# A change to a kernel

A Trainium2 kernel in Tile. Each change is traced through the code before it is run; then its result is given, and at the end why.

## The inputs

From the reference program:

~~~python
D_MODEL = 1024
BATCH = 1
SEQ = 256
DEPTH = 1
ATTN_HEADS = 6
ATTN_HEAD_DIM = 64
ATTN_WIDTH = ATTN_HEADS * ATTN_HEAD_DIM
MOBA_BLOCK = 256
MOBA_TOPK = 3
MOBA_QUERY_CHUNK = 64
SSD_HEADS = 6
SSD_HEAD_DIM = 64
SSD_WIDTH = SSD_HEADS * SSD_HEAD_DIM
SSD_GROUPS = 2
SSD_STATE = 128
SSD_CONV = 4
SSD_CHUNK = 128
XBC_WIDTH = SSD_WIDTH + 2 * SSD_GROUPS * SSD_STATE
POOL_WINDOWS = (2, 4, 8, 16)
POOL_GROUPS = len(POOL_WINDOWS)
POOL_GROUP_DIM = 64
POOL_WIDTH = POOL_GROUPS * POOL_GROUP_DIM
MIX_WIDTH = ATTN_WIDTH + SSD_WIDTH + POOL_WIDTH
IN_PROJ_WIDTH = 3 * ATTN_WIDTH + SSD_WIDTH + XBC_WIDTH + SSD_HEADS + POOL_WIDTH
FFN_HIDDEN = ((8 * D_MODEL // 3 + 255) // 256) * 256
NORM_EPS = 1e-6
NEG_INF = -1e30
CTX_LEN = 256
GRID_W = 64
N_HEADS = 8
HEAD_DIM = 64
D_ATTN = N_HEADS * 2 * HEAD_DIM
D_HYENA = D_MODEL
SHORT_CONV = 3
FILTER_EMB = 33
FILTER_ORDER = 64
DECAY_TARGET = 1e-2
FAST_DECAY_PCT = 0.3
SLOW_DECAY_PCT = 1.5
D_FF = 2816
ROPE_THETA = 10000.0
def setup_inputs(seed=0):
    out = dict(first_inputs(seed))
    for name, value in second_inputs(seed + 1).items():
        if name != "x":
            out[name + "_2"] = value
    return out
def setup_inputs(seed=0):
    import zlib
    import numpy as np
    out = dict(_drawn_inputs(seed))
    spreads = {}
    factors = {'conv_b': 3.688,
     'b_ada_2': 3.528,
     'norm_g_2': 4.758,
     'hy_conv_b_2': 8.0,
     'filt_b1_2': 6.502,
     'filt_b2_2': 5.885,
     'filt_b3_2': 4.794,
     'filt_freq_2': 8.0,
     'lambda_k1_2': 8.0,
     'subln_g_2': 8.0}
    for name, (base, spread) in spreads.items():
        noise = np.random.default_rng([zlib.crc32(name.encode()), seed]).standard_normal(out[name].shape)
        drawn = base * np.exp(spread * noise) if base else spread * noise
        out[name] = jnp.asarray(drawn.astype(out[name].dtype))
    for name, factor in factors.items():
        out[name] = (out[name] * factor).astype(out[name].dtype)
    return out
~~~

## The kernel

This version passes the check below. Parts that the changes do not touch are left out, as marked.

~~~python
import math
from contextlib import ExitStack
import numpy as np
import concourse.bass as bass
import concourse.tile as tile
import concourse.bacc as bacc
from concourse import mybir
from concourse.bass_utils import run_bass_kernel_spmd
F32 = mybir.dt.float32
F32R = mybir.dt.float32r
I32 = mybir.dt.int32
AF = mybir.ActivationFunctionType
OP = mybir.AluOpType
AX = mybir.AxisListType
T = 256
DM = 1024
HID1 = 2816
HID2 = 2816
EPS = 1e-6
NEG = -1e30
LAM_INIT = 0.8 - 0.6 * math.exp(-0.3 * 0)
CHUNK = 256
WIN_BLOCKS = ([("xbc", i) for i in range(7)] + [("z", i) for i in range(3)] + [("p", i) for i in range(2)]
              + [("q", i) for i in range(3)] + [("k", i) for i in range(3)])
WIN_START = {"q": 0, "k": 384, "v": 768, "z": 1152, "xbc": 1536, "dt": 2432, "p": 2438}
def groups_of(npairs, per):
    out = []
    i = 0
    while i < npairs:
        n = min(per, npairs - i)
        out.append((i, n))
        i += n
    return out
class Cols:
    def __init__(self):
        self.n = 0
        self.at = {}
    def add(self, name, n):
        self.at[name] = (self.n, n)
        self.n += n
PARAMS = Cols()
for _name, _n in (("norm_ffn", 8), ("norm_g", 48), ("b_ada", 72),
                  ("conv_w", 28), ("conv_b", 7), ("ssd_norm", 3), ("pool_scale", 2), ("d_skip", 3),
                  ("hy_w", 72), ("hy_b", 24), ("hy_bias", 8), ("fb1", 1), ("fb2", 1), ("fb3", 1),
                  ("ffreq", 1), ("dt_bias", 6), ("a_log", 6), ("subln", 128)):
    PARAMS.add(_name, _n)
def cols(v):
    v = np.asarray(v, dtype=np.float32).reshape(-1, 128)
    return v.T
def rows(v):
    v = np.asarray(v).reshape(1, -1)
    return np.broadcast_to(v, (128, v.shape[1]))
def pad128(v):
    out = np.zeros((128, 1), np.float32)
    out[:v.shape[0], 0] = v
    return out
def kblocks(w):
    k, n = w.shape
    return w.reshape(k // 128, 128, n).transpose(1, 0, 2)
def chunked(w, width=CHUNK):
    k, n = w.shape
    return np.ascontiguousarray(
        w.reshape(k // 128, 128, n // width, width).transpose(2, 1, 0, 3))
def wide(w):
    k, n = w.shape
    return np.ascontiguousarray(
        w.reshape(2, k // 256, 128, n // 512, 512).transpose(3, 0, 2, 1, 4))
def down_groups(w, groups):
    return np.concatenate([wide(w[p0 * 256:(p0 + n) * 256]).reshape(-1) for p0, n in groups])
CAT_ORDER = (4, 5, 6, 7, 3, 0, 1, 2)
# ... lines 71 to 130 left out
def prep(i):
# ... lines 132 to 137 left out
    p = {
        "norm_ffn": cols(g["norm_ffn"]),
        "norm_g": cols(g["norm_g_2"]), "b_ada": cols(g["b_ada_2"]),
        "conv_w": cols(g["conv_w"]), "conv_b": cols(g["conv_b"]), "ssd_norm": cols(g["ssd_norm"]),
        "pool_scale": cols(g["pool_scale"]), "d_skip": cols(np.repeat(g["d_skip"].reshape(-1), 64)),
        "hy_w": cols(g["hy_conv_w_2"]), "hy_b": cols(g["hy_conv_b_2"]), "hy_bias": cols(g["hy_bias_2"]),
        "fb1": pad128(g["filt_b1_2"][0]), "fb2": pad128(g["filt_b2_2"][0]), "fb3": pad128(np.tile(g["filt_b3_2"][0], 2)),
        "ffreq": pad128(np.tile(g["filt_freq_2"][0], 2)), "dt_bias": rows(g["dt_bias"]), "a_log": rows(g["a_log"]),
# ... lines 146 to 155 left out
    a["w_v1"] = np.ascontiguousarray(kblocks(np.concatenate([w_in[:, 1024:1152], w_in[:, 2432:2438]], axis=1)))
    pw = np.zeros((128, 2, 128), np.float32)
    for q in range(4):
        o = 64 * (q % 2)
        pw[o:o + 64, q // 2, o:o + 64] = g["pool_w"][0, q]
    a["pool_w"] = pw
    a["w_out"] = wide(g["w_out"][0].reshape(8, 128, DM)[list(CAT_ORDER)].reshape(DM, DM))
    a["w_gu"] = chunked(g["w_gate_up"][0])
# ... lines 164 to 178 left out
def body(ctx, tc, A, out, dbg=None):
    nc = tc.nc
    V, S, P, PE = nc.vector, nc.scalar, nc.gpsimd, nc.tensor
    dbg = dbg or {}
    cst = ctx.enter_context(tc.tile_pool(name="cst", bufs=1))
    wp = ctx.enter_context(tc.tile_pool(name="wp", bufs=1))
    big = ctx.enter_context(tc.tile_pool(name="big", bufs=1))
    tmp = ctx.enter_context(tc.tile_pool(name="tmp", bufs=1))
    psp = ctx.enter_context(tc.tile_pool(name="psp", bufs=1, space=bass.MemoryType.PSUM))
    NB8 = 13
    def view(t, shape):
        n = 1
        for d_ in shape[1:]:
            n *= d_
        v = t[0:shape[0], 0:n]
        if len(shape) == 3:
            v = v.rearrange("p (a b) -> p a b", a=shape[1])
        elif len(shape) == 4:
            v = v.rearrange("p (a b c) -> p a b c", a=shape[1], b=shape[2])
        elif len(shape) == 5:
            v = v.rearrange("p (a b c d) -> p a b c d", a=shape[1], b=shape[2], c=shape[3])
        return v
    def new(pool, cap, shape, dt, name, tag, bufs):
        return view(pool.tile([128, cap], dt, name=name, tag=tag, bufs=bufs), shape)
    def s8(name, shape, dt=F32):
        return new(big, 2048, shape, dt, name, "s8", NB8)
    def t2(name, shape, dt=F32):
        return new(tmp, 512, shape, dt, name, "t2", 6)
    def t1(name, shape, dt=F32):
        return new(tmp, 256, shape, dt, name, "t1", 6)
    def stat_acc(name):
        return new(tmp, 256, [128, T], F32, name, "stat", 1)
    def tiny(name, shape):
        return new(tmp, 16, shape, F32, name, "tiny", 16)
    def mm_ps(name, shape):
        return new(psp, 512, shape, F32, name, "mm", 4)
    def sm_ps(name, shape):
        return new(psp, 512, shape, F32, name, "sm", 4)
    def show(name, ap):
        if name in dbg:
            nc.sync.dma_start(dbg[name], ap)
    def f(ap):
        return ap.bitcast(F32)
    x = s8("x", [128, 2, DM])
    ident = cst.tile([128, 128], F32, name="ident")
    prm = cst.tile([128, PARAMS.n], F32, name="prm")
    gmix = cst.tile([128, 8], F32, name="gmix")
    for tb in range(2):
        for c in range(2):
            nc.sync.dma_start(x[:, tb, c * 512:c * 512 + 512], A["x"][tb, :, c * 512:c * 512 + 512])
        if tb == 0:
            nc.sync.dma_start(ident, A["ident"])
            nc.sync.dma_start(gmix, A["gmix"])
    def pc(name, j=0, n=1):
        o, _ = PARAMS.at[name]
        return prm[:, o + j:o + j + n]
    ones = cst.tile([128, 128], F32, name="ones")
    V.memset(ones, 1.0)
    def split(src, hi, lo, eng=None):
        S.copy(hi, src)
        (eng or V).tensor_tensor(lo, src, f(hi), op=OP.subtract)
    def chunk(src, kb, w, eng=None, parts=2):
        raw = new(wp, 2048, [128, kb, w], F32, "raw", "raw", 3)
# ... lines 242 to 257 left out
        def get(k, c0, c1):
            i, kk = (0, k) if k < h0 else (1, k - h0)
            return his[i][:, kk, c0:c1], los[i][:, kk, c0:c1]
        return get
    def flat(name, off, kb, w=CHUNK):
        src = A[name]
        return bass.AP(tensor=src.tensor, offset=src.offset + off, ap=[[kb * w, 128], [w, kb], [1, w]])
    def mm3(ps, wpair, xpair, first, last):
        wh, wl = wpair
        xh, xl = xpair
        PE.matmul(ps, wh, xh, start=first, stop=False)
        PE.matmul(ps, wh, xl, start=False, stop=False)
        return PE.matmul(ps, wl, xh, start=False, stop=last)
    def fm_block(ps, get, c0, hh, hl, ks):
        for n, k in enumerate(ks):
            mm = mm3(ps, get(k, c0, c0 + 128), (hh(k), hl(k)), n == 0, n == len(ks) - 1)
        return mm
    def fm_pair(items, hh, hl, ks):
        for n, k in enumerate(ks):
            for ps, get, c0 in items:
                mm3(ps, get(k, c0, c0 + 128), (hh(k), hl(k)), n == 0, n == len(ks) - 1)
    def tm_block(ps, get, w, hh, hl, tb, ks):
        t0 = tb * 128
        for n, k in enumerate(ks):
            wh, wl = get(k, 0, w)
            xh, xl = hh(k)[:, t0:t0 + 128], hl(k)[:, t0:t0 + 128]
            PE.matmul(ps, xh, wh, start=n == 0, stop=False)
            PE.matmul(ps, xh, wl, start=False, stop=False)
            PE.matmul(ps, xl, wh, start=False, stop=n == len(ks) - 1)
    def wide_part(ps, get, hh, hl, tb, k0, n, first, last):
        t0 = tb * 128
        for i in range(n):
            wh, wl = get(i, 0, 512)
            xh, xl = hh(k0 + i)[:, t0:t0 + 128], hl(k0 + i)[:, t0:t0 + 128]
            PE.matmul(ps, xh, wh, start=first and i == 0, stop=False)
            PE.matmul(ps, xh, wl, start=False, stop=False)
            PE.matmul(ps, xl, wh, start=False, stop=last and i == n - 1)
    def kb_of(t):
        return lambda k: t[:, k, :]
    def rsqrt(y, m, n):
        mh = tiny("mh", [128, n])
        q = tiny("nq", [128, n])
        V.tensor_scalar(y.bitcast(I32), m.bitcast(I32), -0.5, 1597463007.0, op0=OP.mult, op1=OP.add)
        V.tensor_scalar(mh, m, -0.5, None, op0=OP.mult)
        for _ in range(3):
            V.tensor_tensor(q, y, y, op=OP.mult)
            V.tensor_tensor(q, q, mh, op=OP.mult)
            V.scalar_tensor_tensor(y, q, 1.5, y, op0=OP.add, op1=OP.mult)
    def sumsq(dst, src, eng=None):
        n = src.shape[-1]
        jk = new(tmp, 512, [128, n], F32, "jq", "t2", 6) if n <= 512 else wada("jq", [128, n])
        if eng is V:
            V.scalar_tensor_tensor(jk, src, 1.0, src, op0=OP.mult, op1=OP.mult, accum_out=dst)
        else:
            S.activation(jk, src, AF.Square, accum_out=dst)
    def rstd(parts, scale=None):
        k = parts.shape[1]
        m = tiny("m", [128, k])
# ... lines 316 to 318 left out
        col = [slice(j, j + 1) for j in range(k)]
        if scale is None:
            for j, c in enumerate(col):
                V.tensor_scalar(m[:, c], parts[:, j, 0:1], parts[:, j, 1:2], EPS * DM, op0=OP.add, op1=OP.add)
        else:
            for j, c in enumerate(col):
                V.tensor_scalar(m[:, c], parts[:, j, 0:1], parts[:, j, 1:2], scale[:, c], op0=OP.add, op1=OP.mult)
            for j, c in enumerate(col):
                V.tensor_scalar(m[:, c], m[:, c], scale[:, c], EPS * DM, op0=OP.mult, op1=OP.add)
        V.tensor_scalar(y.bitcast(I32), m.bitcast(I32), -0.5, 1597463007.0 + 5 * 2 ** 23, op0=OP.mult, op1=OP.add)
        V.tensor_scalar(mh, m, -0.5 / DM, None, op0=OP.mult)
# ... lines 330 to 335 left out
    def by_token(src, r, share=()):
        xn = s8("xn", [128, 2, DM])
        for tb in range(2):
            for c in range(2):
                cs = slice(c * 512, c * 512 + 512)
                if tb == 1 and c in share:
                    V.tensor_scalar(xn[:, tb, cs], src[:, tb, cs], r[tb], None, op0=OP.mult)
                else:
                    S.activation(xn[:, tb, cs], src[:, tb, cs], AF.Copy, scale=r[tb])
        return xn
    def halves(r):
        return [r[:, tb:tb + 1] for tb in range(2)]
    def turn(src, p, ps=None, tbs=(0, 1)):
        if ps is None:
            ps = sm_ps("tr", [128, 2, T])
        for i in range(2):
            b = 2 * p + i
            for tb in tbs:
                PE.transpose(ps[:, i, tb * 128:tb * 128 + 128], src[:, tb, b * 128:b * 128 + 128], ident)
        return ps
    def scaled(ps, p, gcol, shift, hi, lo):
        if shift is None:
            for i in range(2):
                S.activation(hi(2 * p + i), ps[:, i], AF.Copy, scale=gcol(2 * p + i))
                V.scalar_tensor_tensor(lo(2 * p + i), ps[:, i], gcol(2 * p + i), f(hi(2 * p + i)),
                                       op0=OP.mult, op1=OP.subtract)
            return
        t = t2("nt", [128, 2, T])
        for i in range(2):
            b = 2 * p + i
            S.activation(t[:, i], ps[:, i], AF.Identity, bias=shift(b), scale=gcol(b))
            V.tensor_copy(hi(b), t[:, i])
            V.tensor_tensor(lo(b), t[:, i], f(hi(b)), op=OP.subtract)
    def to_features(src, gcol, shift, hi, lo, apart=False):
        if apart:
            ps = [turn(src, p, None, (0,)) for p in range(4)]
        for p in range(4):
            scaled(turn(src, p, ps[p], (1,)) if apart else turn(src, p), p, gcol, shift, hi, lo)
    grows = nc.dram_tensor("grows", [4, DM], F32, kind="Internal").ap()
    def row_of(dst, col, i):
        nc.sync.dma_start(bass.AP(tensor=grows.tensor, offset=grows.offset + i * DM, ap=[[1, 128], [128, 8]]), col)
        nc.sync.dma_start(dst, bass.AP(tensor=grows.tensor, offset=grows.offset + i * DM, ap=[[0, 128], [1, DM]]))
    def bcast_tok(r):
        ps = sm_ps("rb", [128, T])
        for j in range(2):
            b = t1("rbc", [128, 128])
            V.tensor_copy(b, r[:, j:j + 1].to_broadcast([128, 128]))
            PE.matmul(ps[:, j * 128:j * 128 + 128], b, ident, start=True, stop=True)
        return ps
    def pair_new(nm):
        return s8(nm + "h", [128, 8, T], F32R), s8(nm + "l", [128, 8, T], F32R)
    def wada(name, shape):
        return new(tmp, DM, shape, F32, name, "wada", 3)
    hh, hl = pair_new("hx")
    K8 = list(range(8))
    HH, HL = kb_of(hh), kb_of(hl)
# ... lines 392 to 403 left out
    mod = cst.tile([128, 72], F32, name="mod")
    modc = cst.tile([128, 40], F32, name="modc")
    def ada(j0, j1):
        for c in range(j0, j1):
            w = wada("wada", [128, DM])
            nc.sync.dma_start(w, A["w_ada"][c])
            if c < 40:
                jk = wada("jk", [128, DM])
                V.scalar_tensor_tensor(jk, w, 1.0, cc[:, 1], op0=OP.mult, op1=OP.mult, accum_out=modc[:, c:c + 1])
            V.scalar_tensor_tensor(w, w, 1.0, cc[:, 0], op0=OP.mult, op1=OP.mult, accum_out=mod[:, c:c + 1])
    kscr = nc.dram_tensor("kscr", [128, 4, DM], F32, kind="Internal").ap()
    fs = cst.tile([128, 8], F32, name="fsum")
    def hyena_filter():
# ... lines 417 to 427 left out
        MAGIC = 12582912.0
        for l in range(3):
            M_ = 128 if l == 2 else 64
            wl_ = fw[0:kk, 2:4].rearrange("p a b -> p (a b)") if l == 2 else fw[0:kk, l]
            ps = sm_ps("fm", [M_, T])
            PE.matmul(ps, wl_, cur[0:kk], start=True, stop=True)
            y = t1("fy", [M_, T])
            V.tensor_scalar(y, ps, pc(("fb1", "fb2", "fb3")[l])[0:M_], pc("ffreq")[0:M_], op0=OP.add, op1=OP.mult)
            n = t1("fn", [M_, T])
            V.tensor_scalar(n, y, 1.0 / (2 * math.pi), MAGIC, op0=OP.mult, op1=OP.add)
            V.tensor_scalar(n, n, MAGIC, None, op0=OP.subtract)
            for cst_ in (C1, C2, C3):
                V.scalar_tensor_tensor(y, n, -cst_, y, op0=OP.mult, op1=OP.add)
# ... lines 441 to 455 left out
        for hf in range(2):
# ... lines 457 to 459 left out
            for tb in range(2):
                dec = t2("dec", [128, 512])
                nc.sync.dma_start(dec, A["decay"][:, tb, cs])
                for i in range(2):
                    ps = sm_ps("pf", [128, 512])
                    PE.matmul(ps, (cur, cud)[i][:, tb * 128:tb * 128 + 128], fw4[:, cs], start=True, stop=True)
                    V.tensor_tensor(fsd[:, i, tb], ps, dec, op=OP.mult)
# ... lines 467 to 471 left out
                yield
            psn = sm_ps("psn", [128, 4])
            for c in range(4):
                for tb in range(2):
# ... lines 476 to 482 left out
        for hf, fsd in enumerate(fsds):
            cs = slice(hf * 512, hf * 512 + 512)
            for i in range(2):
                parts = []
                for par in (i, 1 - i):
                    ps = sm_ps("ks", [128, 512])
                    PE.matmul(ps, tf[:, 2 * par + i], fsd[:, i, par], start=True, stop=True)
                    kt = t2("kt", [128, 512])
# ... lines 491 to 493 left out
                P.tensor_tensor(ks, parts[0], parts[1], op=OP.add)
                P.tensor_tensor(parts[0], parts[0], parts[1], op=OP.subtract)
                for m, k_ in enumerate((ks, parts[0])):
                    nc.sync.dma_start(kscr[:, 2 * i + m, cs], k_)
# ... lines 498 to 509 left out
    def evac_win(ps, items):
        for j, (nm, i) in enumerate(items):
            src = ps[j]
            if nm == "xbc":
                u_ = t1("xu", [128, T])
                V.tensor_tensor(u_, src, rb0, op=OP.mult)
                src = u_
                t = t1("cv", [128, T])
                S.activation(t, src, AF.Identity, bias=pc("conv_b", i), scale=pc("conv_w", 3 * 7 + i))
                for k in range(3):
                    d = 3 - k
                    V.scalar_tensor_tensor(t[:, d:], src[:, :T - d], pc("conv_w", k * 7 + i), t[:, d:],
                                           op0=OP.mult, op1=OP.add)
                S.activation(xc[:, i], t, AF.Silu)
            elif nm == "q":
                V.scalar_tensor_tensor(qk1[:, i], src, 0.125, rb0, op0=OP.mult, op1=OP.mult)
            elif nm == "k":
                V.tensor_tensor(qk1[:, 3 + i], src, rb0, op=OP.mult)
            elif nm == "p":
                V.tensor_tensor(pl[:, i, 16:], src, rb0, op=OP.mult)
            else:
                V.tensor_tensor(z1[:, i], src, rb0, op=OP.mult)
                S.activation(z1[:, i], z1[:, i], AF.Silu)
    win_mm = {}
    def win_chunk(c):
        get = chunk(A["w_in"][c], 8, 256, (None, P if c in (1,2,3,4,5,6,7,8,) else None)) if c else get0
        if c == 0:
            ps = [mm_ps("win", [128, T]) for _ in range(2)]
            fm_pair([(ps[ob], get, ob * 128) for ob in range(2)], HH, HL, K8)
        else:
            ps = mm_ps("win", [128, 2, T])
            ps = [ps[:, ob] for ob in range(2)]
            for ob in range(2):
                mm = fm_block(ps[ob], get, ob * 128, HH, HL, K8)
            win_mm[c] = mm.ins
        evac_win(ps, WIN_BLOCKS[2 * c:2 * c + 2])
    def v_chunk(nm, w):
        getv = chunk(A[nm], 8, w, (None, P))
        ps = mm_ps("p" + nm, [128, 2, w])
        for tb in range(2):
            tm_block(ps[:, tb], getv, w, HH, HL, tb, K8)
        return ps
    def bc6(ap):
        return ap[:, None, :].to_broadcast([128, 2, 6])
    win_chunk(0)
    tri = cst.tile([128, 128], F32, name="tri")
    smask = cst.tile([128, 128], F32, name="smask")
    amask = cst.tile([128, 256], F32, name="amask")
    rope = cst.tile([128, 2, T], F32, name="rope")
    win_chunk(1)
    next(filt)
    win_chunk(2)
    ps = v_chunk("w_v1", 134)
    nc.sync.dma_start(tri, A["tri"])
    nc.sync.dma_start(smask, A["smask"])
    for tb in range(2):
        S.activation(v1[:, tb, 256:384], ps[:, tb, 0:128], AF.Copy, scale=r0[:, tb:tb + 1])
        V.scalar_tensor_tensor(dtr[:, tb], ps[:, tb, 128:134], r0[:, tb:tb + 1], pc("dt_bias", 0, 6),
                               op0=OP.mult, op1=OP.add)
    win_chunk(3)
    win_chunk(4)
    ab = tiny("ab", [128, 2, 6])
    V.scalar_tensor_tensor(ab, dtr, -1.0, dtr, op0=OP.mult, op1=OP.min)
    S.activation(ab, ab, AF.Exp)
    al = tiny("al", [128, 6])
    S.activation(al, pc("a_log", 0, 6), AF.Exp)
    den = tiny("den", [128, 2, 6])
    V.tensor_scalar(den, ab, 2.0, None, op0=OP.add)
    V.reciprocal(den, den)
    V.tensor_tensor(ab, ab, den, op=OP.mult)
    s2_ = tiny("s2", [128, 2, 6])
    V.tensor_tensor(s2_, ab, ab, op=OP.mult)
    pol = tiny("pol", [128, 2, 6])
    V.tensor_scalar(pol, s2_, 2.0 / 17, None, op0=OP.mult)
    for kk in (15, 13, 11, 9, 7, 5, 3):
        V.scalar_tensor_tensor(pol, pol, 2.0 / kk, s2_, op0=OP.add, op1=OP.mult)
    V.scalar_tensor_tensor(pol, pol, 2.0, ab, op0=OP.add, op1=OP.mult)
    dt = tiny("dt", [128, 2, 6])
    V.scalar_tensor_tensor(dt, dtr, 0.0, pol, op0=OP.max, op1=OP.add)
    dta = tiny("dta", [128, 2, 6])
    V.scalar_tensor_tensor(dta, dt, -1.0, bc6(al), op0=OP.mult, op1=OP.mult)
    ps = sm_ps("acu", [128, 2, 6])
    for c in range(2):
        with tc.issue_after(win_mm[4]):
            PE.matmul(ps[:, c], tri, dta[:, c], start=True, stop=True)
    acum = tiny("acum", [128, 2, 6])
    V.tensor_copy(acum, ps)
    ps = sm_ps("tot", [128, 6])
    PE.matmul(ps, ones, dta[:, 0], start=True, stop=True)
    dend = tiny("dend", [128, 6])
    V.tensor_tensor(dend, ps, acum[:, 0], op=OP.subtract)
    S.activation(dend, dend, AF.Exp)
    ssb = s8("ssb", [128, 2048])
    xdt = [ssb[:, 384 * i:384 * i + 384].rearrange("p (a b) -> p a b", a=6) for i in range(2)]
    xdd = ssb[:, 768:1152].rearrange("p (a b) -> p a b", a=6)
    prev = ssb[:, 1152:1536].rearrange("p (a b) -> p a b", a=6)
    GT = ssb[:, 1536:2048].rearrange("p (a b) -> p a b", a=4)
    for c in range(2):
        ps = sm_ps("xT", [128, 6, 64])
        for b in range(3):
            PE.transpose(ps[:, 2 * b:2 * b + 2].rearrange("p a c -> p (a c)"), xc[:, b, c * 128:c * 128 + 128], ident)
        V.tensor_tensor(xdt[c], ps, dt[:, c, :, None].to_broadcast([128, 6, 64]), op=OP.mult)
    V.tensor_tensor(xdd, xdt[0], dend[:, :, None].to_broadcast([128, 6, 64]), op=OP.mult)
    ps = sm_ps("bT", [128, 2, 128])
    for g in range(2):
        PE.transpose(ps[:, g], xc[:, 3 + g, 0:128], ident)
    bT = t1("bT", [128, 2, 128])
    S.copy(bT, ps)
    ps = sm_ps("stt", [128, 6, 64])
    for g in range(2):
        PE.matmul(ps[:, 3 * g:3 * g + 3].rearrange("p a c -> p (a c)"), bT[:, g],
                  xdd[:, 3 * g:3 * g + 3].rearrange("p a c -> p (a c)"), start=True, stop=True)
    S.copy(prev, ps)
    ps = sm_ps("G", [128, 4, 128])
    for g in range(2):
        for c in range(2):
            PE.matmul(ps[:, 2 * g + c], xc[:, 3 + g, c * 128:c * 128 + 128], xc[:, 5 + g, c * 128:c * 128 + 128],
                      start=True, stop=True)
    S.copy(GT, ps)
    def ssd_decay(h):
        g = h // 3
        psa = sm_ps("psa", [128, 2, 128])
        for c in range(2):
            db = t1("db", [128, 128])
            V.tensor_copy(db, dta[:, c, h:h + 1].to_broadcast([128, 128]))
            PE.matmul(psa[:, c], db, tri, start=True, stop=True)
        M = t2("M", [128, 3, 128])
        S.activation(M[:, 2], psa[:, 1], AF.Exp)
        for c in range(2):
            V.scalar_tensor_tensor(M[:, c], psa[:, c], acum[:, c, h:h + 1], smask, op0=OP.subtract, op1=OP.add)
        S.activation(M[:, 0:2], M[:, 0:2], AF.Exp)
        V.tensor_tensor(M[:, 2], M[:, 2], xc[:, 5 + g, 128:256], op=OP.mult)
        V.tensor_tensor(M[:, 0:2], M[:, 0:2], GT[:, 2 * g:2 * g + 2], op=OP.mult)
        return M
    Ms = {0: ssd_decay(0)}
    for b in range(3):
        psy = sm_ps("psy", [128, T])
        for hh_ in range(2):
            h = 2 * b + hh_
            o = 64 * hh_
            if h < 5:
                Ms[h + 1] = ssd_decay(h + 1)
            M = Ms.pop(h)
            PE.matmul(psy[o:o + 64, 0:128], xdt[0][:, h], M[:, 0], start=True, stop=True)
            PE.matmul(psy[o:o + 64, 128:256], xdt[1][:, h], M[:, 1], start=True, stop=False)
            PE.matmul(psy[o:o + 64, 128:256], prev[:, h], M[:, 2], start=False, stop=True)
        V.scalar_tensor_tensor(xc[:, b], xc[:, b], pc("d_skip", b), psy, op0=OP.mult, op1=OP.add)
    next(filt)
    win_chunk(5)
    next(filt)
    csrc = A["cc"]
    nc.sync.dma_start(cc, bass.AP(tensor=csrc.tensor, offset=csrc.offset, ap=[[0, 128], [DM, 2], [1, DM]]))
    S.activation(cc, cc, AF.Silu)
    nc.sync.dma_start(amask, A["amask"])
    nc.sync.dma_start(rope, A["rope"])
    ch, cl = pair_new("cat")
    gsel = cst.tile([128, 3, 2], F32, name="gsel")
    V.memset(gsel, 0.0)
    V.memset(gsel[:, 0, 0:1], 1.0)
    V.memset(gsel[0:64, 1, 0:1], 1.0)
    V.memset(gsel[64:128, 1, 1:2], 1.0)
    V.memset(gsel[:, 2, 1:2], 1.0)
    ys = z1
    sq = wada("ysq", [128, 3, T])
    for b in range(3):
        V.tensor_tensor(ys[:, b], xc[:, b], z1[:, b], op=OP.mult)
        S.activation(sq[:, b], ys[:, b], AF.Square)
    ps = sm_ps("gst", [128, 2, 2])
    for tb in range(2):
        for b in range(3):
            PE.matmul(ps[:, tb], sq[:, b, tb * 128:tb * 128 + 128], gsel[:, b], start=b == 0, stop=b == 2)
    m = tiny("m", [128, 2, 2])
    V.tensor_scalar(m, ps, 1.0 / 192, EPS, op0=OP.mult, op1=OP.add)
    r = tiny("r", [128, 2, 2])
    rsqrt(r.rearrange("p a b -> p (a b)"), m.rearrange("p a b -> p (a b)"), 4)
    rbs = []
    for tb in range(2):
        RB = t2("RB", [128, 2, 192])
        V.tensor_copy(RB, r[:, tb, :, None].to_broadcast([128, 2, 192]))
        rbs.append(RB.rearrange("p a b -> p (a b)"))
    for b in range(3):
        ps = sm_ps("rbg", [128, T])
        for tb in range(2):
            PE.matmul(ps[:, tb * 128:tb * 128 + 128], rbs[tb][:, b * 128:b * 128 + 128], ident, start=True, stop=True)
        t = t1("nt", [128, T])
        V.scalar_tensor_tensor(t, ys[:, b], pc("ssd_norm", b), ps, op0=OP.mult, op1=OP.mult)
        split(t, ch[:, 3 + b], cl[:, 3 + b])
    pinv = t2("pinv", [128, 2, T])
    nc.sync.dma_start(pinv, A["pinv"])
    pw = cst.tile([128, 2, 128], F32, name="pw")
    nc.sync.dma_start(pw, A["pool_w"])
    A0, A1 = plm[:, 1], plm[:, 2]
    D = slice(16, 16 + T)
    def sh(n):
        return slice(16 - n, 16 + T - n)
    P.tensor_tensor(A0[:, :, D], pl[:, :, D], pl[:, :, sh(1)], op=OP.add)
    P.tensor_tensor(A1[64:128, 0, D], A0[64:128, 0, D], A0[64:128, 0, sh(2)], op=OP.add)
    P.tensor_tensor(A1[:, 1, D], A0[:, 1, D], A0[:, 1, sh(2)], op=OP.add)
    P.tensor_copy(A1[0:64, 0, D], A0[0:64, 0, D])
    P.tensor_tensor(A0[:, 1, D], A1[:, 1, D], A1[:, 1, sh(4)], op=OP.add)
    P.tensor_tensor(A1[64:128, 1, D], A0[64:128, 1, D], A0[64:128, 1, sh(8)], op=OP.add)
    P.tensor_copy(A1[0:64, 1, D], A0[0:64, 1, D])
    P.tensor_tensor(A1[:, :, D], A1[:, :, D], pinv, op=OP.mult)
    P.tensor_tensor(A1[:, :, D], A1[:, :, D], pl[:, :, D], op=OP.subtract)
    for b in range(2):
        ps = sm_ps("pp", [128, T])
        PE.matmul(ps, pw[:, b], A1[:, b, D], start=True, stop=True)
        S.activation(ch[:, 6 + b], ps, AF.Copy, scale=pc("pool_scale", b))
        V.scalar_tensor_tensor(cl[:, 6 + b], ps, pc("pool_scale", b), f(ch[:, 6 + b]), op0=OP.mult, op1=OP.subtract)
    for c in (6, 7, 8):
        win_chunk(c)
    ps = v_chunk("w_v0", 256)
    for tb in range(2):
        S.activation(v1[:, tb, 0:256], ps[:, tb], AF.Copy, scale=r0[:, tb:tb + 1])
    def att_soft(h):
        b, o = h // 2, 64 * (h % 2)
        sc = sm_ps("sc", [128, 3, 128])
        PE.matmul(sc[:, 0], qk1[o:o + 64, b, 0:128], qk1[o:o + 64, 3 + b, 0:128], start=True, stop=True)
        PE.matmul(sc[:, 1:3].rearrange("p a c -> p (a c)"), qk1[o:o + 64, b, 128:256], qk1[o:o + 64, 3 + b, :],
                  start=True, stop=True)
        sm = t2("sm", [128, 3, 128])
        nm = tiny("nm", [128, 2])
        ssum = tiny("ssum", [128, 2])
        for i, (c0, c1) in enumerate(((1, 3), (0, 1))):
            w = sm[:, c0:c1].rearrange("p a c -> p (a c)")
            V.tensor_tensor(w, sc[:, c0:c1].rearrange("p a c -> p (a c)"), amask[:, 128 * i:256], op=OP.add)
            V.tensor_reduce(nm[:, i:i + 1], w, axis=AX.X, op=OP.max, negate=True)
            S.activation(w, w, AF.Exp, bias=nm[:, i:i + 1], accum_out=ssum[:, i:i + 1])
        V.reciprocal(ssum, ssum)
        for i, (c0, c1) in enumerate(((1, 3), (0, 1))):
            w = sm[:, c0:c1].rearrange("p a c -> p (a c)")
            if i:
                V.tensor_scalar(w, w, ssum[:, i:i + 1], None, op0=OP.mult)
            else:
                S.mul(w, w, ssum[:, i:i + 1])
        return sm
    Ps = {0: att_soft(0)}
    for b in range(3):
        po = sm_ps("po", [128, T])
        for hh_ in range(2):
            h = 2 * b + hh_
            o = 64 * hh_
            if h < 5:
                Ps[h + 1] = att_soft(h + 1)
            next(filt, None)
            sm = Ps.pop(h)
            pt = sm_ps("pt", [128, 3, 128])
            for i in range(3):
                PE.transpose(pt[:, i], sm[:, i], ident)
            PT = t2("PT", [128, 3, 128])
            S.copy(PT, pt)
            PE.matmul(po[o:o + 64, :], v1[:, 0, h * 64:h * 64 + 64], PT[:, 0:2].rearrange("p a c -> p (a c)"),
                      start=True, stop=False)
            PE.matmul(po[o:o + 64, 128:256], v1[:, 1, h * 64:h * 64 + 64], PT[:, 2], start=False, stop=True)
        split(po, ch[:, b], cl[:, b])
    show("cat_h", f(ch))
    show("cat_l", f(cl))
    CH, CL = (lambda i: ch[:, CAT_ORDER[i]]), (lambda i: cl[:, CAT_ORDER[i]])
    sq1 = tiny("sq1", [128, 2, 2])
    hh, hl = pair_new("hf")
    HFH, HFL = kb_of(hh), kb_of(hl)
    wps = {(c, tb): mm_ps("wo", [128, 512]) for c in range(2) for tb in range(2)}
    for half in range(2):
        for c in range(2):
            get = chunk(A["w_out"][c, half], 4, 512, (V, P))
            for tb in range(2):
                wide_part(wps[c, tb], get, CH, CL, tb, 4 * half, 4, half == 0, half == 1)
                if half:
                    d = x[:, tb, c * 512:c * 512 + 512]
                    V.tensor_tensor(d, d, wps[c, tb], op=OP.add)
                    sumsq(sq1[:, tb, c:c + 1], d)
    show("x1", x)
    xn = by_token(x, halves(rstd(sq1)), (0, 1))
    for _ in range(5):
        next(filt, None)
    to_features(xn, lambda b: pc("norm_ffn", b), None, HFH, HFL)
    for _ in filt:
        pass
    show("fs", fs)
    def up_single(h_, wname, npairs, p, hid, q, eng):
        SH, SL = h_
        ga = chunk(A[wname][p], 8, 256, eng if p == 0 else None)
        ua = chunk(A[wname][npairs + p], 8, 256, eng if p == 0 else None)
        pg = mm_ps("pg", [128, 2, T])
        pu = mm_ps("pu", [128, 2, T])
        if p == 0:
            for ob in range(2):
                fm_pair([(pg[:, ob], ga, ob * 128), (pu[:, ob], ua, ob * 128)], SH, SL, K8)
        else:
            for ps, get in ((pg, ga), (pu, ua)):
                for ob in range(2):
                    fm_block(ps[:, ob], get, ob * 128, SH, SL, K8)
        a = new(tmp, 512, [128, 2, T], F32, "sg", "sg", 2)
        S.activation(a, pg, AF.Silu)
        ins = V.tensor_tensor(a, a, pu, op=OP.mult)
        split(a, hid[q // 2][:, q % 2, 0], hid[q // 2][:, q % 2, 1])
        return ins
    def up_joint(jh, jl, wname, npairs, p, hid, q):
        ga = chunk(A[wname][p], 8, 256)
        ua = chunk(A[wname][npairs + p], 8, 256)
        pg = [mm_ps("pg", [128, 512]) for _ in range(2)]
        pu = [mm_ps("pu", [128, 512]) for _ in range(2)]
        if p == 0:
            for s_ in (1, 0):
                cs = slice(s_ * T, s_ * T + T)
                SH, SL = (lambda k: jh(k)[:, cs]), (lambda k: jl(k)[:, cs])
                for ob in range(2):
                    fm_pair([(pg[ob][:, cs], ga, ob * 128), (pu[ob][:, cs], ua, ob * 128)], SH, SL, K8)
        else:
            for ps, get in ((pg, ga), (pu, ua)):
                for ob in range(2):
                    fm_block(ps[ob], get, ob * 128, jh, jl, K8)
        for ob in range(2):
            a = new(tmp, 512, [128, 512], F32, "sg", "sg", 2)
            S.activation(a, pg[ob], AF.Silu)
            ins = V.tensor_tensor(a, a, pu[ob], op=OP.mult)
            split(a, hid[q][:, 0, ob], hid[q][:, 1, ob])
        return ins
    def piece(wdn, off, n, c, half, eng=None):
        return chunk(flat(wdn, off + (2 * c + half) * n * 128 * 512, n, 512), n, 512, eng)
    def down(wdn, off, kb, streams, first, last, tail=False, eng=None, ahead={}):
        n = kb // 2
        def load(c, half, eng=None):
            return ahead.get((c, half)) or piece(wdn, off, n, c, half, eng)
        if tail:
            (h_, l_), sink = streams[0]
            ps = {(c, tb): mm_ps("pd", [128, 512]) for c in range(2) for tb in range(2)}
            for c in range(2):
                get = load(c, 0)
                for tb in range(2):
                    wide_part(ps[c, tb], get, h_, l_, tb, 0, n, True, False)
            gets = [load(c, 1) for c in range(2)]
            for tb in range(2):
                for c in range(2):
                    wide_part(ps[c, tb], gets[c], h_, l_, tb, n, n, False, True)
                    sink(ps[c, tb], c, tb, first, last)
            return
        for c in range(2):
            ps = {(i, tb): mm_ps("pd", [128, 512]) for i in range(len(streams)) for tb in range(2)}
            for half in range(2):
                get = load(c, half, eng if c == 1 else None)
                for i, ((h_, l_), sink) in enumerate(streams):
                    for tb in range(2):
                        wide_part(ps[i, tb], get, h_, l_, tb, half * n, n, half == 0, half == 1)
                        if half:
                            sink(ps[i, tb], c, tb, first, last)
    def ffn_single(h_, wup, wdn, npairs, groups, sink, each=None, hook=None, tail=False, eng=None):
        off = 0
        for gi, (p0, n) in enumerate(groups):
            hid = [s8("hid", [128, 2, 2, 2, T], F32R) for _ in range((n + 1) // 2)]
            for q in range(n):
                ins = up_single(h_, wup, npairs, p0 + q, hid, q, eng)
                if each:
                    with tc.issue_after(ins.ins):
                        each(p0 + q)
            acc = (lambda k: hid[k // 4][:, (k // 2) % 2, 0, k % 2], lambda k: hid[k // 4][:, (k // 2) % 2, 1, k % 2])
            last = gi == len(groups) - 1
            if last and hook:
                hook()
            down(wdn, off, 2 * n, [(acc, sink)], gi == 0, last, tail and last)
            off += 2 * n * 128 * DM
    ADA1 = (1, 1, 2, 1, 2, 1, 2, 1, 2, 1, 2)
    ADA2 = (5, 6, 6, 6, 6, 6, 6, 6, 6, 3, 0)
    acc_ = [0]
    def ada_next(n):
        j0, j1 = acc_[0], acc_[0] + n
        if n == 0:
            return
        ada(j0, j1)
        acc_[0] = j1
        V.tensor_tensor(mod[:, j0:j1], mod[:, j0:j1], pc("b_ada", j0, n), op=OP.add)
        if j0 < 40:
            j1 = min(j1, 40)
            V.tensor_tensor(modc[:, j0:j1], modc[:, j0:j1], pc("b_ada", j0, j1 - j0), op=OP.add)
    def a_col(nm, m_, sc_, g_):
        t = cst.tile([128, 8], F32, name=nm)
        V.scalar_tensor_tensor(t, m_[:, 8 * sc_:8 * sc_ + 8], 1.0, pc("norm_g", 8 * g_, 8), op0=OP.add, op1=OP.mult)
        return lambda b: t[:, b:b + 1]
    def sh_col(m_, k):
        return lambda b: m_[:, 8 * k + b:8 * k + b + 1]
    def g_col(nm, m_, k, g_, half):
        t = cst.tile([128, 8], F32, name=nm)
        V.scalar_tensor_tensor(t, m_[:, 8 * k:8 * k + 8], 0.5 if half else 1.0, pc("norm_g", 8 * g_, 8),
                               op0=OP.mult, op1=OP.mult)
        return t
    cx = s8("ctx", [128, 2, DM])
    for tb in range(2):
        nc.sync.dma_start(cx[:, tb], A["ctx"][tb])
    joint = []
    def jpart(i, s_):
        return lambda k: joint[2 * i + k // 4][:, k % 4, s_ * T:s_ * T + T]
    def ctx_norm():
        joint.extend(s8("j", [128, 4, 512], F32R) for _ in range(4))
        sq = tiny("sqc", [128, 2, 2])
        for tb in range(2):
            for c in range(2):
                sumsq(sq[:, tb, c:c + 1], cx[:, tb, c * 512:c * 512 + 512])
        to_features(by_token(cx, halves(rstd(sq))), a_col("Ac0", modc, 1, 0), sh_col(modc, 0), jpart(0, 1), jpart(1, 1))
    sq2, sq2g = tiny("sq2", [128, 2, 2]), tiny("sq2g", [128, 2, 2])
    fin = {}
    def sink1(ps, c, tb, first, last):
        cs = slice(c * 512, c * 512 + 512)
        d = x[:, tb, cs]
        V.tensor_tensor(d, d, ps, op=OP.add)
        if last:
            if not fin:
                fin["g"] = s8("gfin", [128, 2048])[:, 0:DM]
                src = A["gfin"]
                nc.sync.dma_start(fin["g"], bass.AP(tensor=src.tensor, offset=src.offset, ap=[[0, 128], [1, DM]]))
                fin["x"] = s8("xg", [128, 2, DM])
            g = fin["x"][:, tb, cs]
            V.tensor_tensor(g, d, fin["g"][:, cs], op=OP.mult)
            sumsq(sq2[:, tb, c:c + 1], d)
            sumsq(sq2g[:, tb, c:c + 1], g)
    ffn_single((HFH, HFL), "w_gu", "w_dn", HID1 // 256, GRP1, sink1,
               each=lambda p: ada_next(ADA1[p]), hook=ctx_norm)
    show("x2", x)
    xg = fin["x"]
    r1 = rstd(sq2)
    r12 = rstd(sq2g, r1)
    V.tensor_tensor(r12, r12, r1, op=OP.mult)
    to_features(by_token(xg, halves(r12), (0, 1)), a_col("Ax0", mod, 1, 0), sh_col(mod, 0), jpart(0, 0), jpart(1, 0))
    for tb in range(2):
        S.activation(x[:, tb], xg[:, tb], AF.Copy, scale=r1[:, tb:tb + 1])
    show("xs", x)
    def post_norm(acc, r, res, tb, to=None, sqn=None, eng=None):
        for c in range(2):
            cs = slice(c * 512, c * 512 + 512)
            d = res[:, tb, cs]
            V.scalar_tensor_tensor(d, acc[:, tb, cs], r, d, op0=OP.mult, op1=OP.add)
            if to is not None:
                nc.sync.dma_start(to[tb, :, cs], d)
            if sqn is not None:
                sumsq(sqn[:, tb, c:c + 1], d, eng)
    def next_input(acc, sq, res, acol, scol, h_, apart=False):
        sqn = tiny("sqn", [128, 2, 2])
        if apart:
            r = [rstd(sq[:, tb:tb + 1]) for tb in range(2)]
            rn = []
            for tb in range(2):
                post_norm(acc, r[tb], res, tb, None, sqn, (V, None)[tb])
                rn.append(rstd(sqn[:, tb:tb + 1]))
        else:
            r = halves(rstd(sq))
            for tb in range(2):
                post_norm(acc, r[tb], res, tb, None, sqn)
            rn = halves(rstd(sqn))
        to_features(by_token(res, rn, (0,) if apart else (0, 1)), acol, scol, kb_of(h_[0]), kb_of(h_[1]), apart)
    def into_mixer(nm, acc, sq, res, m_):
        h_ = pair_new("hm" + nm)
        next_input(acc, sq, res, a_col("A2" + nm, m_, 4, 2), sh_col(m_, 3), h_)
        return h_
# ... lines 962 to 964 left out
        def sink(ps, c, tb, first, last):
            cs = slice(c * 512, c * 512 + 512)
            d = acc[:, tb, cs]
            if first:
                S.copy(d, ps)
            else:
                V.tensor_tensor(d, d, ps, op=OP.add)
            if last:
                sumsq(sq[:, tb, c:c + 1], d)
                V.tensor_tensor(d, d, row()[:, cs], op=OP.mult)
# ... lines 975 to 1006 left out
    HH, HL, CHH, CHL = kb_of(hh), kb_of(hl), kb_of(hch), kb_of(hcl)
# ... lines 1008 to 1015 left out
    nlam = cst.tile([128, 1], F32, name="nlam")
    V.scalar_tensor_tensor(nlam, lam[:, 0:1], -1.0, lam[:, 1:2], op0=OP.mult, op1=OP.add)
    V.tensor_scalar(nlam, nlam, LAM_INIT, None, op0=OP.subtract)
    sg = cst.tile([128, 128], F32, name="sg8")
    V.tensor_scalar(sg, pc("subln", 0, 128), 1.0 - LAM_INIT, None, op0=OP.mult)
    def rotate(dst, ps, scale, eng):
        w = wada("rot", [128, 2, 2, T])
        src, sw = w[:, 0], w[:, 1]
        if scale is None:
            S.copy(src, ps)
        else:
            S.mul(src, ps, scale)
        V.stream_shuffle(sw, src, [(i + 16) % 32 for i in range(32)])
        eng.tensor_tensor(sw, sw, rope[:, None, 1, :].to_broadcast([128, 2, T]), op=OP.mult)
        eng.tensor_tensor(src, src, rope[:, None, 0, :].to_broadcast([128, 2, T]), op=OP.mult)
        eng.tensor_tensor(dst, src, sw, op=OP.add)
# ... lines 1032 to 1034 left out
        ps = mm_ps("pq", [128, 2, T])
# ... lines 1036 to 1038 left out
    LOW, HIGH = slice(0, 64), slice(64, 128)
    def proj_kv(c):
        kk = s8("kk", [128, 2, 2, 2 * T], F32R)
        get = chunk(A["w_in2"][16 + c], 8, 256)
        def stack(src, c0):
            d0, d1 = kk[:, 0, :, c0:c0 + T], kk[:, 1, :, c0:c0 + T]
            S.copy(d0[LOW], src[LOW])
            V.tensor_tensor(d0[HIGH], src[LOW], f(d0[LOW]), op=OP.subtract)
            S.copy(d1[HIGH], src[HIGH])
            V.tensor_tensor(d1[LOW], src[HIGH], f(d1[HIGH]), op=OP.subtract)
        ps = mm_ps("pk", [128, 2, T])
        for ob in range(2):
# ... lines 1051 to 1054 left out
        ps = mm_ps("pkc", [128, 2, T])
# ... lines 1056 to 1063 left out
        S.copy(qq[LOW, 1], src[HIGH])
        V.tensor_tensor(qq[LOW, 2], src[LOW], f(qq[LOW, 0]), op=OP.subtract)
        V.tensor_tensor(qq[HIGH, 2], src[HIGH], f(qq[HIGH, 1]), op=OP.subtract)
        vv = wada("vc", [128, 2, 2, 256])
        get = chunk(A["w_in2"][20 + c], 8, 256)
# ... lines 1069 to 1075 left out
    def diff_soft(kk, qq, hh_, qb):
# ... lines 1077 to 1080 left out
        for mp in range(2):
            r_ = (LOW, HIGH)[mp]
            sc = sm_ps("dsc", [128, 512])
            PE.matmul(sc, qq[:, mp, hh_, qs], kk[:, mp, hh_, :], start=True, stop=False)
            PE.matmul(sc, qq[r_, 2, hh_, qs], kk[r_, mp, hh_, :], start=False, stop=True)
# ... lines 1086 to 1095 left out
    def flush(n):
        while len(waiting) > n:
            waiting.pop(0)()
    def heads(c, kk, qq, vv):
# ... lines 1100 to 1103 left out
        def values(h, qb, PT):
            po = sm_ps("dpo", [128, 128])
            for i in range(4):
                PE.matmul(po, PT[:, i], vv[:, i // 2, i % 2, h * 128:h * 128 + 128], start=i == 0, stop=i == 3)
            S.copy(o[:, h, qb], po)
            jk = t1("jo", [128, 128])
            S.activation(jk, po, AF.Square, accum_out=ss[:, 2 * h + qb:2 * h + qb + 1])
        def finish():
            V.tensor_scalar(ss, ss, 1.0 / 128, EPS, op0=OP.mult, op1=OP.add)
            rr = tiny("rr", [128, 4])
            rsqrt(rr, ss, 4)
            ps = sm_ps("oT", [128, 2, T])
            for h, qb in todo:
                V.scalar_tensor_tensor(o[:, h, qb], o[:, h, qb], rr[:, 2 * h + qb:2 * h + qb + 1], sg,
                                       op0=OP.mult, op1=OP.mult)
                PE.transpose(ps[:, h, qb * 128:qb * 128 + 128], o[:, h, qb], ident)
            split(ps, oh[:, 2 * c:2 * c + 2], ol[:, 2 * c:2 * c + 2])
        for n, (h, qb) in enumerate(todo):
            if n + 1 < len(todo):
                soft[todo[n + 1]] = diff_soft(kk, qq, *todo[n + 1])
            p = soft.pop((h, qb))
            pt = sm_ps("dpt", [128, 4, 128])
            for i in range(4):
                PE.transpose(pt[:, i], p[:, i * 128:i * 128 + 128], ident)
            PT = new(tmp, 512, [128, 4, 128], F32, "dPT", "sg", 2)
# ... lines 1129 to 1140 left out
    def conv3(dst, src, blk):
        S.activation(dst, src, AF.Identity, bias=pc("hy_b", blk), scale=pc("hy_w", 24 + blk))
        V.scalar_tensor_tensor(dst[:, 1:], src[:, :T - 1], pc("hy_w", blk), dst[:, 1:], op0=OP.mult, op1=OP.add)
        V.scalar_tensor_tensor(dst[:, :T - 1], src[:, 1:], pc("hy_w", 48 + blk), dst[:, :T - 1],
                               op0=OP.mult, op1=OP.add)
    def hy_chunk(c):
        get = chunk(A["w_in2"][c], 8, 256)
        ps = mm_ps("pz", [128, 2, T])
        for ob in range(2):
            fm_block(ps[:, ob], get, ob * 128, HH, HL, K8)
        return ps
    for c in range(4):
        ps = hy_chunk(4 + c)
        for ob in range(2):
            conv3(u[:, 2 * c + ob], ps[:, ob], 8 + 2 * c + ob)
        ps = hy_chunk(8 + c)
# ... lines 1157 to 1167 left out
    def conv_time(qc):
        ps = sm_ps("uTp", [128, 2, 2, 128])
        for par in range(2):
            for c in range(2):
                PE.transpose(ps[:, par, c], u[:, 2 * qc + c, par::2], ident)
        uTs[qc] = t2("uT", [128, 2, 256])
        S.copy(uTs[qc].rearrange("p a (b c) -> p a b c", b=2), ps)
        for blk in (2 * qc, 2 * qc + 1):
            P.tensor_scalar(u[:, blk], u[:, blk], pc("hy_bias", blk), None, op0=OP.mult)
    def conv_freq(qc):
        uT = uTs.pop(qc)
        kq = wada("kq", [128, 4, 256])
        nc.sync.dma_start(kq, kscr[:, :, qc * 256:qc * 256 + 256])
        pa = sm_ps("pre", [128, 2, 256])
        pb = sm_ps("pim", [128, 2, 256])
        for i, par, dst in ((0, 0, pa[:, 0]), (1, 1, pa[:, 1]), (0, 1, pb[:, 0]), (1, 0, pb[:, 1])):
            PE.matmul(dst, tf[:, 2 * par + i], uT[:, par], start=True, stop=True)
        KA, KB = kq[:, 0:2], kq[:, 2:4]
# ... lines 1186 to 1188 left out
        w, sp = wsp[:, 0], wsp[:, 1]
        for m, op in enumerate((OP.add, OP.subtract)):
            V.tensor_tensor(w[:, :, m], ta, pb, op=op)
        tb_ = t2("tb", [128, 2, 256])
        tc_ = t2("tc", [128, 2, 256])
        V.tensor_tensor(ta, w[:, 0], KA, op=OP.mult)
        P.tensor_tensor(tb_, w[:, 1], KB, op=OP.mult)
        V.tensor_tensor(ta, ta, tb_, op=OP.subtract)
        P.tensor_tensor(tc_, w[:, 0], KB, op=OP.mult)
        V.tensor_tensor(tb_, w[:, 1], KA, op=OP.mult)
        V.tensor_tensor(tb_, tb_, tc_, op=OP.add)
        for i, y in enumerate((ta, tb_)):
            for m, op in ((i, OP.add), (1 - i, OP.subtract)):
                V.tensor_tensor(sp[:, m, i], y[:, 0], y[:, 1], op=op)
        sps[qc] = sp
    def conv_back(qc):
        sp = sps.pop(qc)
        for c in range(2):
            blk = 2 * qc + c
            ps = sm_ps("yfm", [128, 2, 128])
            for par in range(2):
                for i in range(2):
# ... lines 1211 to 1217 left out
    STAGES = {0: ((0, 0), ), 1: ((1, 0), ), 3: ((2, 0), (0, 1), ), 4: ((1, 1), ), 6: ((2, 1), (0, 2), ), 7: ((1, 2), ), 9: ((2, 2), (0, 3), ), 10: ((1, 3), ), 12: ((2, 3), )}
    done = [0]
    def between():
        for stage, qc in STAGES.get(done[0], ()):
            (conv_time, conv_freq, conv_back)[stage](qc)
        done[0] += 1
    for c in range(4):
        ps = hy_chunk(c)
# ... lines 1226 to 1232 left out
    def gate(nm, base):
        th = s8(nm, [128, 8, T])
        for c in range(4):
            get = chunk(A["w_in2"][base + c], 8, 256)
            ps = mm_ps("pgt", [128, 2, T])
            for ob in range(2):
                fm_block(ps[:, ob], get, ob * 128, HH, HL, K8)
            S.activation(th[:, 2 * c:2 * c + 2], ps, AF.Tanh, scale=0.5)
            between()
        return th
# ... lines 1243 to 1245 left out
        ps = mm_ps("pda", [128, 2, T])
# ... lines 1247 to 1249 left out
        V.scalar_tensor_tensor(d, d, 1.0, ps, op0=OP.add, op1=OP.mult)
# ... lines 1251 to 1259 left out
    for c in range(4):
        get = chunk(A["w_hy"][c], 8, 256)
        ps = mm_ps("phy", [128, 2, T])
# ... lines 1263 to 1265 left out
        V.scalar_tensor_tensor(d, d, 1.0, ps, op0=OP.add, op1=OP.mult)
        V.tensor_tensor(d, d, th[0][:, 2 * c:2 * c + 2], op=OP.add)
        S.mul(mh_[:, 2 * c:2 * c + 2], d, 0.5)
        V.scalar_tensor_tensor(ml_[:, 2 * c:2 * c + 2], d, 0.5, f(mh_[:, 2 * c:2 * c + 2]),
                               op0=OP.mult, op1=OP.subtract)
    MH, ML = kb_of(mh_), kb_of(ml_)
    yo = s8("yo", [128, 2, DM])
# ... lines 1273 to 1290 left out
def kernel(**inputs):
    arrays = prep(inputs)
    nc = bacc.Bacc("TRN2", target_bir_lowering=False, num_devices=1)
    A = {}
    feed = {}
    for k, v in arrays.items():
        nm = "in_" + k + "_dram"
        A[k] = nc.dram_tensor(nm, v.shape, F32, kind="ExternalInput").ap()
        feed[nm] = v
    out = nc.dram_tensor("out_0_dram", (2, 128, DM), F32, kind="ExternalOutput").ap()
# ... lines 1301 to 1305 left out
~~~

## The check

Each version is built for the chip and then run in the instruction-level simulator with its race detector on. The run must end, and the outputs must be finite and agree with the reference within bounds. A version can fail by a data race, a semaphore race, a deadlock, NaN or inf, wrong values, a read of memory that it has not written, or a refusal by the build. The simulator fills memory that was never written with NaN and refuses most reads of bytes that still belong to an earlier tile. Tile gives a tile its slot at its first write; tiles of one tag take their slots in the order in which the code first writes them, while other ready work may be reordered; a deadlock over slots is found when the kernel is built.

## Change 1, to the kernel above

~~~diff
--- before.py
+++ after.py
@@ -711,11 +711,6 @@
     P.tensor_copy(A1[0:64, 1, D], A0[0:64, 1, D])
     P.tensor_tensor(A1[:, :, D], A1[:, :, D], pinv, op=OP.mult)
     P.tensor_tensor(A1[:, :, D], A1[:, :, D], pl[:, :, D], op=OP.subtract)
-    for b in range(2):
-        ps = sm_ps("pp", [128, T])
-        PE.matmul(ps, pw[:, b], A1[:, b, D], start=True, stop=True)
-        S.activation(ch[:, 6 + b], ps, AF.Copy, scale=pc("pool_scale", b))
-        V.scalar_tensor_tensor(cl[:, 6 + b], ps, pc("pool_scale", b), f(ch[:, 6 + b]), op0=OP.mult, op1=OP.subtract)
     for c in (6, 7, 8):
         win_chunk(c)
     ps = v_chunk("w_v0", 256)
@@ -752,6 +747,12 @@
             if h < 5:
                 Ps[h + 1] = att_soft(h + 1)
             next(filt, None)
+            if h == 1:
+                for b in range(2):
+                    ps = sm_ps("pp", [128, T])
+                    PE.matmul(ps, pw[:, b], A1[:, b, D], start=True, stop=True)
+                    S.activation(ch[:, 6 + b], ps, AF.Copy, scale=pc("pool_scale", b))
+                    V.scalar_tensor_tensor(cl[:, 6 + b], ps, pc("pool_scale", b), f(ch[:, 6 + b]), op0=OP.mult, op1=OP.subtract)
             sm = Ps.pop(h)
             pt = sm_ps("pt", [128, 3, 128])
             for i in range(3):
~~~

### Trace

1. Hunk one removes the two-trip "pp" loop after the pool-window chain: per trip one "sm" PSUM tile, a matmul from `pw` and `A1`, a ScalarE write of `ch[:, 6 + b]` and a VectorE write of `cl[:, 6 + b]`. Hunk two puts the same four lines inside the attention loop, under `if h == 1:`, after `next(filt, None)` and before `sm = Ps.pop(h)`. Tags touched: "sm" (4 buffers, one bank each). SBUF touched: `pw`, `plm`, `ch`, `cl`, `prm`.

2. Does the block run exactly once? `h = 2 * b + hh_` takes 0..5; h is 1 at outer b = 0, hh_ = 1. It runs once, with both inner trips.

3. The inner loop is `for b in range(2)`, inside the outer `for b in range(3)`. Python has one function scope here, so the inner loop rebinds the outer `b`. After the inner loop `b` is 1, where the outer iteration had 0. Which lines read `b` afterwards in that outer trip? `h` and `o` were computed before: h = 1, o = 64. `Ps.pop(h)`, the v1 slices and `po[o:o + 64, :]` use h and o. hh_ = 1 is the last inner trip. Then comes `split(po, ch[:, b], cl[:, b])`, which uses `b`.

4. By hand: outer trip 0, hh_ = 0: h = 0, `att_soft(1)` is called, P and PT are made, po rows 0..63 are written. hh_ = 1: h = 1, `att_soft(2)`, the pool block sets b = 0 then 1, po rows 64..127 are written. `split` then writes `ch[:, 1]` and `cl[:, 1]`, not block 0. Outer trip 1: the `for` iterator assigns b = 1, h = 2 and 3, and `split` writes `ch[:, 1]` again. Outer trip 2: b = 2, `split` writes block 2. Hence block 0 of `ch` and `cl` receives no write from this loop.

5. Does another line write `ch[:, 0]`? `ch, cl = pair_new("cat")` allocates `[128, 8, T]` from tag "s8" without a fill. Printed writers are `split(t, ch[:, 3 + b], cl[:, 3 + b])` for blocks 3..5, the pool lines for 6 and 7, and the attention `split` for 0..2. `att_soft` has its own local `b`, which neither helps nor harms. So block 0 has no writer.

6. Is block 0 read? `CAT_ORDER = (4, 5, 6, 7, 3, 0, 1, 2)`, and `CH` returns `ch[:, CAT_ORDER[i]]`. In half 1, `wide_part(..., 4 * half, 4, ...)` reads k = 4..7, i.e. blocks 3, 0, 1, 2. At k = 5 the matmul takes `ch[:, 0]` and `cl[:, 0]` as stationary operands. These 256 columns of both tiles were never written under this allocation.

7. What do the bytes hold? "s8" has 13 slots, each 2048 fp32 columns per partition. Earlier printed users include `x`, `hx` pair and `ssb`; whether `cat` takes a fresh slot or a released one depends partly on allocations in left-out lines. In a fresh slot the bytes are NaN fill; in a reused one they belong to an earlier tile and the read is refused. Either way the read is of memory without a write, met at the w_out matmul, before any output is formed.

8. PSUM for "sm" at the new place: by h = 1 the current holders are `po`, then `sc` of `att_soft(2)`, possibly tiles made inside `filt`, and the two "pp" tiles, then `pt`. `po` was first written at h = 0 and stays live until `split`. With four slots, po plus rotating three: each "pp" has its two readers right after its matmul, and `sc` is read by the two `V.tensor_tensor(w, sc...)` lines already issued. Order po, pt(0), sc(2), pp0, pp1, pt(1): a slot released by earlier readers is always obtainable without waiting for po, so no cycle arises from these lines. The filter's left-out lines cannot be counted.

9. Are the moved operands still intact? `A1` is `plm[:, 2]` and `pw` is in "cst"; `plm`'s allocation is not shown, yet reads extend its life until the later matmul. `win_chunk(6..8)` covers WIN_BLOCKS 12..17, q and k only, so `pl` is not rewritten. `ch[:, 6]` and `cl[:, 7]` are needed in half 0 of w_out, later than h = 1. ScalarE and VectorE both only read the "pp" bank, and Tile orders them. This move alone is sound.

10. Weighing: the rebinding of `b` is certain on every schedule. Block 0 of `cat` goes unwritten, and the first consequence is the w_out read at k = 5, a read of unwritten memory; NaN in the output or wrong values would only follow it. The forecast is failure by such a read.

Verdict before the run: it reads memory that it has not written, or goes out of bounds (chance of passing: 3 in 100).

### Result

The version read memory that it had not written, or went out of bounds.

~~~text
RuntimeError: Attempt to read data for sbuf tensor cath_881 (id: 127) accessed memory that's uninitialized
~~~

## Trying a fix

Steps 3 to 6 found this fault: the pool loop rebinds `b`, so block 0 is never written. The message's `cath_881` is the tile named "cat" + "h", that is `ch`, reported as uninitialized. The repair has to keep the outer `b`; a name of its own for the pool index does so.

~~~diff
--- before.py
+++ after.py
@@ -749,9 +749,9 @@
             next(filt, None)
             if h == 1:
-                for b in range(2):
+                for pb_ in range(2):
                     ps = sm_ps("pp", [128, T])
-                    PE.matmul(ps, pw[:, b], A1[:, b, D], start=True, stop=True)
-                    S.activation(ch[:, 6 + b], ps, AF.Copy, scale=pc("pool_scale", b))
-                    V.scalar_tensor_tensor(cl[:, 6 + b], ps, pc("pool_scale", b), f(ch[:, 6 + b]), op0=OP.mult, op1=OP.subtract)
+                    PE.matmul(ps, pw[:, pb_], A1[:, pb_, D], start=True, stop=True)
+                    S.activation(ch[:, 6 + pb_], ps, AF.Copy, scale=pc("pool_scale", pb_))
+                    V.scalar_tensor_tensor(cl[:, 6 + pb_], ps, pc("pool_scale", pb_), f(ch[:, 6 + pb_]), op0=OP.mult, op1=OP.subtract)
             sm = Ps.pop(h)
             pt = sm_ps("pt", [128, 3, 128])
~~~

With `pb_` as the pool index, `split(po, ch[:, b], cl[:, b])` writes blocks 0, 1 and 2 again, and the pool lines still write 6 and 7. The remaining risk is the longer life of `plm` across the filter steps and window chunks, whose left-out allocations may want its slot, and the four "sm" slots beside the live `po`. Each "pp" tile has readers that need nothing later, so a deadlock looks unlikely. Chance of passing: 90 in 100.

The patched version passed the check.

The run confirms that the index name was the fault: with `pb_` the version passes (not run on a chip). The patch cures it; block 0 is again written with the attention output, and the pool block stays at `h == 1`, so nothing of the change is given up. By the code, saving the outer `b` in another name at the start of each outer trip, outside the `if h == 1:`, and giving that name to `split` would mend it too (not run). The feared slot shortage for "sm" and `plm` did not show.

## Why change 1 failed

The rule that a read needs an earlier write is the check's; that one function has one `b`, whichever loop binds it, is plain Python in the code. Before the change the pool loop ended before the attention loop began, and each outer trip then bound `b` afresh, so `split` saw 0, 1 and 2.

A chip would be harmed too, by the code alone: head pair 0 would be missing from the mix, and stale bytes multiplied in its place (not run).

The trace in hindsight. The forecast was right. Steps 3 and 4 decided it, and steps 5 and 6 recount correctly.

Step 7 left open whether the bytes were fresh or an earlier tile's; the message says "uninitialized". That step, the filter count in step 8 and the `plm` allocation in step 9 rested on left-out lines. The patched version keeps the block at `h == 1` and passes, which settles the doubts of steps 8 and 9 in the simulator.

One detail of step 8 is false: its order "po, pt(0)" is reversed, since a tile takes its slot at its first write and the transposes into `pt` at h = 0 come before the first matmul into `po`. The verdict does not rest on it.

To carry over. When a block with its own loop is moved into another loop's body, check whether its loop variable is the outer one's name and is read later in the same outer trip, then list which slices of the shared tile still have a writer.
